# Hybrid SSD, short-convolution and gated-LRU layers with two convolutional FFNs

A Trainium2 kernel in Tile, and a series of changes to it. Each change is traced through the code, then its result is given.

Activations lie with features on the 128 partitions and 1092 token columns in the free dimension, and `product` and `seven` take operands split into high and low float32r parts and sum three matmuls for each term in PSUM. `chunks` adds an output projection into the eight residual tiles `XR`: for each chunk, except a last one whose `done` is a `Finish`, it takes weights with `out_weights` in two halves, one for p = 0 to 3 and one for p = 4 to 7, and after the last chunk's sum for tile m it calls `done(m)`. `Pairs` then builds the operands of `seven`, a product with seven block multiplications, and `Ready` is a stepwise generator that turns two `raw` weight tiles into `a2`, `a1`, `s31` and `s24` in `ring` slots. Tile orders conflicting reads and writes, and a tile waits at its first write until a slot of its tag is free: `raw` has 2, `wh` and `wl` have 4 each, `ring` has 8.

## The inputs

The reference program's inputs, by name, type and shape:

~~~text
x_prompt: float32 [1, 1024, 1024]
x_sample: float32 [1, 64, 1024]
state_ssd_conv: float32 [1, 3, 1536]
state_ssd: float32 [1, 16, 64, 128]
state_sconv: float32 [1, 2, 1024]
state_lru_conv: float32 [1, 3, 1024]
state_lru: float32 [1, 1024]
state_ffn_conv: float32 [2, 1, 2, 2816]
norm_mix: float32 [2, 1024]
norm_ffn: float32 [2, 1024]
norm_final: float32 [1024]
ab_w_in: float32 [1024, 5648]
ssd_conv_w: float32 [4, 1536]
ssd_conv_b: float32 [1536]
ssd_dt_bias: float32 [16]
ssd_a_log: float32 [16]
ssd_d: float32 [16]
ssd_norm: float32 [1024]
sc_conv_w: float32 [3, 1024]
sc_conv_b: float32 [1024]
ab_w_out: float32 [2048, 1024]
lru_w_in: float32 [1024, 2048]
lru_conv_w: float32 [4, 1024]
lru_conv_b: float32 [1024]
lru_wa: float32 [4, 256, 256]
lru_ba: float32 [4, 256]
lru_wx: float32 [4, 256, 256]
lru_bx: float32 [4, 256]
lru_lambda: float32 [1024]
lru_w_out: float32 [1024, 1024]
ffn_w_in: float32 [2, 1024, 5632]
ffn_conv_w: float32 [2, 3, 2816]
ffn_conv_b: float32 [2, 2816]
ffn_w_out: float32 [2, 2816, 1024]
~~~

## The kernel

This version passes the check below. Parts that the changes do not touch are left out, as marked.

~~~python
import numpy as np
import concourse.bacc as bacc
import concourse.bass as bass
import concourse.tile as tile
from concourse import mybir
from concourse.bass_utils import run_bass_kernel_spmd
F = mybir.dt.float32
R = mybir.dt.float32r
AF = mybir.ActivationFunctionType
OP = mybir.AluOpType
P = 128
D = 1024
KT = D // P
L = 1024
LS = 64
PAD = 4
S0 = L + PAD
T = S0 + LS
NB = 3
BL = T // NB
SB = 428
RB = T - 2 * SB
NCH = L // P
H = 16
FT = 22
EPS = 1e-6
CONVS = {"ssd": (12, 4), "sc": (8, 3), "lru": (8, 4), "ffn0": (FT, 3), "ffn1": (FT, 3)}
def columns():
    at, n = {}, 0
    for k in ("mix0", "mix1", "fn0", "fn1", "fin", "ssdn"):
        at[k] = n
        n += KT
    for k, (c, w) in CONVS.items():
        at[k + "_w"], at[k + "_b"], at[k + "_h"] = n, n + c * w, n + c * (w + 1)
        n += c * (2 * w)
    for k, c in (("ba", 8), ("bx", 8), ("lam", 8), ("st", 8), ("dsk", 8), ("dtb", 1), ("alog", 1)):
        at[k] = n
        n += c
    return at, n
AT, NPAR = columns()
def b3(t):
    return t[:, 0:T].rearrange("p (b n) -> p b n", b=NB)
def program(nc, tc, a, ctx):
    V, S, G, TE = nc.vector, nc.scalar, nc.gpsimd, nc.tensor
    const = ctx.enter_context(tc.tile_pool(name="const", bufs=1))
    sl = ctx.enter_context(tc.tile_pool(name="sl", bufs=1))
    wp = ctx.enter_context(tc.tile_pool(name="wp", bufs=1))
    sm = ctx.enter_context(tc.tile_pool(name="sm", bufs=1))
    pm = ctx.enter_context(tc.tile_pool(name="pm", bufs=2, space=bass.MemoryType.PSUM))
    pa = ctx.enter_context(tc.tile_pool(name="pa", bufs=2, space=bass.MemoryType.PSUM))
    dram = ctx.enter_context(tc.tile_pool(name="dram", bufs=1, space=bass.MemoryType.DRAM))
    n_of = {}
    def slot(tag, bufs, dt=F, cols=T):
        n_of[tag] = n_of.get(tag, 0) + 1
        full = 3 * SB if tag == "x2" else cols
        return sl.tile([P, full], dt, tag=tag, bufs=bufs, name=f"{tag}{n_of[tag]}")[:, 0:cols]
    def x0(dt=R, cols=T):
        return slot("x0", 8, dt, cols)
    def x1(dt=R, cols=T):
        return slot("x1", 8, dt, cols)
    def x2(dt=R, cols=T):
        return slot("x2", 8, dt, cols)
    def xr(dt=F, cols=T):
        return x2(dt, cols)
    def ring(dt=F, cols=T):
        return slot("ring", 8, dt, cols)
    def wk(cols=T):
        return slot("wk", 5, F, cols)
    def conv_buffer():
        return slot("wk", 5, F, T + PAD)
    def small(shape, tag, bufs=1, dt=F):
        n_of[tag] = n_of.get(tag, 0) + 1
        return sm.tile(shape, dt, tag=tag, bufs=bufs, name=f"{tag}{n_of[tag]}")
    def psum():
        n_of["pm"] = n_of.get("pm", 0) + 1
        return pm.tile([P, NB, 512], F, tag="pm", name=f"pm{n_of['pm']}")
    def aux():
        n_of["pa"] = n_of.get("pa", 0) + 1
        return pa.tile([P, 4, P], F, tag="pa", name=f"pa{n_of['pa']}")
    def scratch(name, shape):
        return dram.tile(shape, F, name=name, tag=name)
    par = const.tile([P, NPAR], F, name="par")
    nc.scalar.dma_start(par, a["par"])
    idm = const.tile([P, 2, P], F, name="idm")
    nc.scalar.dma_start(idm, a["idm"])
    ident, tri = idm[:, 0], idm[:, 1]
    ones = const.tile([P, P], F, name="ones")
    G.memset(ones, 1.0)
    eps = const.tile([P, 1], F, name="eps")
    G.memset(eps, EPS)
    def col(key, i=0, n=1, rows=P):
        return par[0:rows, AT[key] + i:AT[key] + i + n]
    half = CONVS["ssd"][0] * (CONVS["ssd"][1] + 1)
    V.tensor_scalar_mul(col("ssd_w", 0, half), col("ssd_w", 0, half), 0.5)
    V.tensor_scalar_mul(col("ba", 0, 16), col("ba", 0, 16), 0.5)
    keep = {k: const.tile([P, n, 2, w - 1], F, name="keep_" + k) for k, (n, w) in CONVS.items()}
    keep_lru = const.tile([P, 8, 2], F, name="keep_lru")
    def weights(src):
        out = []
        n = n_of["w"] = n_of.get("w", 0) + 1
        raws = wp.tile([P, 1024], F, tag="raw", bufs=2, name=f"raw{n}")
        nc.sync.dma_start(raws, src)
        for i in range(2):
            n = n_of["w"] = n_of.get("w", 0) + 1
            raw = raws[:, i * 512:(i + 1) * 512]
            h = wp.tile([P, 512], R, tag="wh", bufs=4, name=f"wh{n}")
            l = wp.tile([P, 512], R, tag="wl", bufs=4, name=f"wl{n}")
# ... lines 108 to 111 left out
    def piece(w, j):
        at = slice(j % 4 * P, (j % 4 + 1) * P)
        return w[j // 4][0][:, at], w[j // 4][1][:, at]
    between, ticks = [], {"n": 0}
    def step():
        if between:
            try:
                next(between[0])
            except StopIteration:
                between.pop(0)
    def tick():
        ticks["n"] += 1
        if ticks["n"] % 2 == 0 or len(between) > 1:
            step()
    def rest():
        while between:
            step()
    def product(ps, terms):
        n = len(terms) * 3
        i = 0
        for (wh, wl), (xh, xl) in terms:
            for w, x in ((wh, xh), (wl, xh), (wh, xl)):
                for b in range(NB):
                    TE.matmul(ps[:, b, 0:BL], w, x[:, b * BL:(b + 1) * BL], start=i == 0, stop=i == n - 1)
                i += 1
            tick()
    ahead, split_last = {}, {}
    def prefetch(key):
        ahead[key] = weights(a[key[0]][key[1:]])
    def project(key, xs):
        if key not in ahead:
            prefetch(key)
        w = ahead.pop(key)
        ps = psum()
        product(ps, [(piece(w, k), xs[k]) for k in range(KT)])
        return ps[:, :, 0:BL]
    def split(src, make):
        h, l = make(R), make(R)
        S.activation(h, src, AF.Copy)
        V.tensor_sub(l, src, h.bitcast(F))
        return h, l
    def split_scaled(src, scale):
        h, l = x0(R), x1(R)
        S.activation(h, src, AF.Copy, scale=scale)
        split_last[0] = V.scalar_tensor_tensor(l, src, scale, h.bitcast(F), op0=OP.mult, op1=OP.subtract).ins
        return h, l
    def sum_square(ss, src, first):
        if first:
            S.activation(ss, src, AF.Square)
        else:
            sq = wk()
            S.activation(sq, src, AF.Square)
            V.tensor_add(ss, ss, sq)
    def rms(ss, width, more=None):
        v, r, out = wk(), wk(), ss if more is None else more
        for b in range(NB):
            at = slice(b * BL, (b + 1) * BL)
            ps = aux().rearrange("p a b -> p (a b)")[:, 0:BL]
            TE.matmul(ps, ones, ss[:, at], start=True, stop=more is None)
            if more is not None:
                TE.matmul(ps, ones, more[:, at], start=False, stop=True)
            rstd(ps, v[:, at], r[:, at], out[:, at], width)
        return out
    def rstd(sums, v, r, out, width):
        S.activation(r, sums, AF.Abs_reciprocal_sqrt, bias=eps, scale=1.0 / width)
        V.tensor_scalar(v, sums, 1.0 / width, EPS, op0=OP.mult, op1=OP.add)
        S.activation(out, r, AF.Square)
        V.scalar_tensor_tensor(out, out, -0.5, v, op0=OP.mult, op1=OP.mult)
        V.scalar_tensor_tensor(out, out, 1.5, r, op0=OP.add, op1=OP.mult)
    def history(cb, kind, i):
        n = CONVS[kind][1] - 1
        G.memset(cb[:, 0:PAD], 0.0)
        G.tensor_copy(cb[:, PAD + S0 - n:PAD + S0], col(kind + "_h", i * n, n))
    def conv(cb, kind, i, out):
        w = CONVS[kind][1]
        history(cb, kind, i)
        G.tensor_copy(keep[kind][:, i, 0], cb[:, PAD + L - w + 1:PAD + L])
        G.tensor_copy(keep[kind][:, i, 1], cb[:, PAD + T - w + 1:PAD + T])
        at = PAD - w + 1
        S.activation(out, cb[:, at:at + T], AF.Identity, bias=col(kind + "_b", i), scale=col(kind + "_w", i * w))
        for k in range(1, w):
            V.scalar_tensor_tensor(out, cb[:, at + k:at + k + T], col(kind + "_w", i * w + k), out, op0=OP.mult, op1=OP.add)
    def softplus(x, tmp1, tmp2):
# ... lines 195 to 206 left out
        V.scalar_tensor_tensor(x, x, 0.0, ln, op0=OP.max, op1=OP.add)
    class Next:
        order = range(KT)
        ss = None
        def __init__(self, XR, key, spill=None):
            self.XR, self.key, self.xs, self.spill = XR, key, [], spill
        def operands(self, m):
            self.xs.append(split_scaled(self.XR[m], col(self.key, m)))
        def __call__(self, m):
            self.operands(m)
            if self.spill is not None:
                nc.gpsimd.dma_start(self.spill[m], self.XR[m])
            if self.ss is None:
                self.ss, self.n = [slot("ss", 2), slot("ss", 2)], 0
            if self.n < 2:
                S.activation(self.ss[self.n], self.XR[m], AF.Square)
            else:
                sq = wk()
                S.activation(sq, self.XR[m], AF.Square)
                nc.gpsimd.dma_start(self.ss[self.n % 2], sq, accum_op=OP.add)
            self.n += 1
        def rs(self):
            return rms(self.ss[0], D, self.ss[1])
    HK = KT // 2
    B = [slice(0, SB), slice(SB, 2 * SB), slice(2 * SB, T)]
    PLACE = {"b21": (0, B[0]), "b22": (0, B[1]), "k1": (0, B[2]), "t3": (1, B[0]), "t4": (1, B[1]), "k0": (1, B[2]),
             "t1": (2, B[0]), "t2": (2, B[1]), "b11": (2, slice(2 * SB, 3 * SB))}
    class Pairs(Next):
        order = [m for k in range(HK) for m in (k, k + HK)]
        def operands(self, m):
            if m < HK:
                return
            r0, r1 = self.XR[m - HK], self.XR[m]
            w0, w1 = col(self.key, m - HK), col(self.key, m)
            both = slice(0, 2 * SB)
            ta, tb = wk(), wk()
            t1, t2, t3, t4 = ta[:, B[0]], ta[:, B[1]], tb[:, B[0]], tb[:, B[1]]
            h, l = zip(*[(x(R), x(R)) for x in (x0, x1, lambda dt: x2(dt, 3 * SB))])
            def scaled(i, to, x, w, at):
                S.activation(h[i][:, to], x[:, at], AF.Copy, scale=w)
                V.scalar_tensor_tensor(l[i][:, to], x[:, at], w, h[i][:, to].bitcast(F), op0=OP.mult, op1=OP.subtract)
            def plain(i, t):
                S.activation(h[i][:, both], t[:, both], AF.Copy)
                V.tensor_sub(l[i][:, both], t[:, both], h[i][:, both].bitcast(F))
            scaled(0, slice(0, T), r1, w1, slice(0, T))
            S.activation(t4, r0[:, B[0]], AF.Copy, scale=w0)
            V.scalar_tensor_tensor(t1, r0[:, B[1]], w0, t4, op0=OP.mult, op1=OP.subtract)
            V.scalar_tensor_tensor(t2, r1[:, B[1]], w1, t1, op0=OP.mult, op1=OP.subtract)
            V.tensor_sub(t3, t2, t4)
            V.scalar_tensor_tensor(t4, r1[:, B[0]], w1, t2, op0=OP.mult, op1=OP.subtract)
            scaled(1, B[2], r0, w0, B[2])
            scaled(2, slice(2 * SB, 3 * SB), r0, w0, B[0])
            plain(2, ta)
            plain(1, tb)
            self.xs.append((h, l))
            if len(self.xs) > 2:
                self.first.step()
        def part(self, name, k):
            i, at = PLACE[name]
            h, l = self.xs[k]
            return h[i][:, at], l[i][:, at]
    class Ready:
        def __init__(self, key0, key1, swap=False):
            self.w, self.swap = {}, swap
            self.raws = []
            for key in (key0, key1):
                n = n_of["w"] = n_of.get("w", 0) + 1
                raw = wp.tile([P, 1024], F, tag="raw", bufs=2, name=f"raw{n}")
                nc.sync.dma_start(raw, a[key[0]][key[1:]])
                self.raws.append(raw)
            self.steps = self.make()
        def step(self):
            next(self.steps, None)
        def make(self):
            r0, r1 = self.raws
            lo, hi = slice(0, 512), slice(512, 1024)
            def place(name):
                self.w[name] = ring(R, 1024), ring(R, 1024)
            def ready(name, raw):
                h, l = self.w[name]
                S.activation(h, raw, AF.Copy)
                V.tensor_sub(l, raw, h.bitcast(F))
            place("a2")
            ready("a2", r1)
            V.tensor_add(r1[:, hi], r1[:, lo], r1[:, hi])
            V.tensor_sub(r1[:, lo], r0[:, lo], r1[:, lo])
            yield
            place("a1")
            ready("a1", r0)
            V.tensor_sub(r0[:, lo], r1[:, hi], r0[:, lo])
            V.tensor_sub(r0[:, hi], r0[:, hi], r0[:, lo])
            yield
            place("s24")
            place("s31")
            last = [("s24", r0), ("s31", r1)]
            if self.swap:
                last.reverse()
            ready(*last[0])
            yield
            ready(*last[1])
            yield
    def seven(ws, X, put, plain, end, nxt, mode="mid", rs=None):
        ta, tb = psum(), psum()
        pw, v1, v0 = ta[:, 0, 0:SB], ta[:, 1, 0:RB], ta[:, 2, 0:RB]
        px, py, pz = tb[:, 0, 0:SB], tb[:, 1, 0:SB], tb[:, 2, 0:SB]
        def mul(ps, w, half, name, start=True, ks=range(HK)):
            for k in ks:
                at = slice((half * HK + k) * P, (half * HK + k + 1) * P)
                wh, wl = ws.w[w][0][:, at], ws.w[w][1][:, at]
                xh, xl = X.part(name, k)
                for i, (wx, x) in enumerate(((wh, xh), (wl, xh), (wh, xl))):
                    TE.matmul(ps, wx, x, start=start and k == 0 and i == 0, stop=k == HK - 1 and i == 2, skip_group_check=True)
        def held(ps):
            n = n_of["cp"] = n_of.get("cp", 0) + 1
            t = wp.tile([P, 512], F, tag="wh", bufs=4, name=f"cp{n}")[:, 0:SB]
            S.activation(t, ps, AF.Copy)
            return t
        def V1():
            mul(v1, "a2", 0, "k0")
            mul(v1, "a2", 1, "k1", False)
        def V0():
            mul(v0, "a1", 0, "k0")
            mul(v0, "a1", 1, "k1", False)
        def W():
            mul(pw, "a2", 1, "t4")
        def Z1():
            mul(pz, "s31", 1, "t1")
        def Z2():
            mul(pz, "s24", 1, "b22", False)
        def X1():
            mul(px, "a1", 0, "b11")
        def X2():
            mul(px, "s24", 0, "t2", False)
        def X3():
            mul(px, "s31", 0, "t3", False)
        def Y():
            mul(py, "a1", 1, "b21")
        step = nxt.step if nxt is not None else lambda: None
        if mode == "mid":
            W()
# ... lines 347 to 362 left out
        elif mode == "first":
# ... lines 364 to 368 left out
            for k in range(HK):
                mul(px, "a1", 0, "b11", True, [k])
                mul(pz, "s31", 1, "t1", True, [k])
                mul(pw, "a2", 1, "t4", True, [k])
                mul(v1, "a2", 0, "k0", False, [k])
                mul(v0, "a1", 0, "k0", False, [k])
            p1 = held(px)
            p5 = held(pz)
# ... lines 377 to 390 left out
            W()
            p1 = held(px)
            X2()
            w = held(pw)
            V1()
            u2 = held(px)
            V0()
            plain(1, v1)
            Y()
            plain(0, v0)
            put(0, 0, py, p1)
            Z2()
        step()
        X3()
        put(0, 1, pz, u2)
        put(1, 0, px, w)
        put(1, 1, px, p5)
        step()
        end(0)
        end(1)
    def out_weights(w_out, i, n, half):
        out = []
        for q in range(0, n, 2):
            raw = wp.tile([P, 1024], F, tag="raw", bufs=2, name=f"rawo{n_of.setdefault('w', 0)}")
            n_of["w"] += 1
            for j in range(2):
                nc.sync.dma_start(raw[:, j * 512:(j + 1) * 512], w_out[i + q + j, :, half * 512:(half + 1) * 512])
            for j in range(2):
                k = n_of["w"] = n_of["w"] + 1
                h = wp.tile([P, 512], R, tag="wh", bufs=4, name=f"wh{k}")
                l = wp.tile([P, 512], R, tag="wl", bufs=4, name=f"wl{k}")
                S.activation(h, raw[:, j * 512:(j + 1) * 512], AF.Copy)
                V.tensor_sub(l, raw[:, j * 512:(j + 1) * 512], h.bitcast(F))
                out.append((h, l))
        return out
    def chunks(sizes, produce, w_out, XR, done, after, order=range(KT)):
        n, tiles = sum(sizes), []
        order = list(order)
        def until(i):
            while len(tiles) < min(i, n):
                tiles.append(produce(len(tiles)))
        i = 0
        for size in sizes:
            last = i + size == n
            until(i + size + 1)
            if last and isinstance(done, Finish):
                ws = [out_weights(w_out, i, size, half) for half in range(2)]
                done(tiles[i:], list(zip(*ws)))
                return
            ws = out_weights(w_out, i, size, 0)
            for p, m in enumerate(order):
                if p == KT // 2:
                    ws = out_weights(w_out, i, size, 1)
                    if last:
                        after()
                ps = psum()
                at = slice(p % 4 * P, (p % 4 + 1) * P)
                product(ps, [((h[:, at], l[:, at]), x) for (h, l), x in zip(ws, tiles[i:i + size])])
                V.tensor_add(b3(XR[m]), b3(XR[m]), ps[:, :, 0:BL])
                if last:
                    done(m)
            i += size
    class Finish:
        XR = None
        def __call__(self, xs, ws):
            finish(xs, ws, self.XR)
    w_in = "ab_in"
    xin, XGs = [], []
    for k in range(KT):
        t = xr()
        nc.sync.dma_start(t, a["x"][:, k])
        xin.append(t)
        XGs.append(split_scaled(t, col("mix0", k)))
        if k == 0:
            raw_dt = wp.tile([P, 512], F, tag="raw", bufs=2, name="raw_dt")[:, 0:3 * H * KT].rearrange("p (k n) -> p k n", k=KT)
            w_dt = wp.tile([P, 512], R, tag="wh", bufs=4, name="w_dt")[:, 0:3 * H * KT].rearrange("p (k n) -> p k n", k=KT)
            nc.sync.dma_start(raw_dt, a["w_dt"])
            S.activation(w_dt, raw_dt, AF.Copy)
            V.tensor_sub(w_dt[:, :, 2 * H:], raw_dt[:, :, 2 * H:], w_dt[:, :, 0:H].bitcast(F))
        if k == 2:
            prefetch((w_in, 5))
    ss = slot("ss", 2)
    with tc.issue_after(split_last[0]):
        for k in range(KT):
            sum_square(ss, xin[k], k == 0)
    ps = psum()
    for k in range(KT):
        for i in range(2):
            for b in range(NB):
                TE.matmul(ps[0:3 * H, b, 0:BL], w_dt[:, k], XGs[k][i][:, b * BL:(b + 1) * BL], start=k + i == 0, stop=k + i == KT)
    dt16 = ring()
    S.activation(b3(dt16)[0:H], ps[0:H, :, 0:BL], AF.Copy)
    V.tensor_add(b3(dt16)[0:H], b3(dt16)[0:H], ps[32:32 + H, :, 0:BL])
    raw_z = wk()
    S.activation(b3(raw_z), project((w_in, 5), XGs), AF.Copy)
    prefetch((w_in, 0))
    prefetch((w_in, 1))
    RS = rms(ss, D)
    at_d = scratch("at_d", [H, T])
    al_d = scratch("al_d", [H, NCH + 1])
    t1, t2, t3, At, Mk = ring(), ring(), ring(), ring(), ring()
    r16 = slice(0, H)
    V.tensor_mul(dt16[r16], dt16[r16], RS[r16])
    V.tensor_scalar_add(dt16[r16], dt16[r16], col("dtb", rows=H))
    softplus.ln = t3[r16]
# ... lines 496 to 507 left out
    V.tensor_tensor_scan(At[r16], Mk[r16], t1[r16], 0.0, op0=OP.mult, op1=OP.add)
    nc.gpsimd.dma_start(at_d, At[r16])
    ends = small([H, NCH + 1], "ends")
    V.tensor_copy(ends[:, 0:NCH], At[r16, 0:L].rearrange("p (c n) -> p c n", n=P)[:, :, P - 1])
    V.tensor_copy(ends[:, NCH:], At[r16, T - 1:T])
    nc.gpsimd.dma_start(al_d, ends)
    cd = small([P, H, NCH + 1], "cd")
    nc.gpsimd.dma_start(cd, al_d.partition_broadcast(P))
    at_t = small([P, NCH + 1, H], "at_t")
    dt_t = small([P, NCH + 1, H], "dt_t")
    dd_t = small([P, NCH + 1, H], "dd_t")
    def by_token():
        for _ in range(16):
            yield
        for src, dst in ((At, at_t), (dt16, dt_t)):
            pt = aux().rearrange("p a b -> p (a b)")
            G.memset(dst[LS:P, NCH], 0.0)
            for c in range(NCH):
                TE.transpose(pt[:, c * H:(c + 1) * H], src[r16, c * P:(c + 1) * P], ident[r16, r16])
            TE.transpose(pt[0:LS, NCH * H:(NCH + 1) * H], src[r16, S0:T], ident[r16, r16])
            S.activation(dst[:, 0:NCH].rearrange("p c h -> p (c h)"), pt[:, 0:NCH * H], AF.Copy)
            S.activation(dst[0:LS, NCH], pt[0:LS, NCH * H:(NCH + 1) * H], AF.Copy)
# ... lines 530 to 535 left out
    def silu_conv(i, ps, make):
        cb = conv_buffer()
        V.tensor_mul(b3(cb[:, PAD:]), ps, b3(RS))
        out = make()
        conv(cb, "ssd", i, out)
        S.activation(cb[:, 0:T], out, AF.Tanh)
        V.scalar_tensor_tensor(out, cb[:, 0:T], 1.0, out, op0=OP.add, op1=OP.mult)
        return out
    groups = {}
    def group_bc(g):
        bt = silu_conv(8 + g, project((w_in, 2 * g), XGs), xr)
        ct = silu_conv(10 + g, project((w_in, 1 + 2 * g), XGs), xr)
        return bt, ct
    def group_prepare(g, bt, ct):
# ... lines 550 to 552 left out
        for q in range(2):
            pq, pb = aux(), aux()
            for j in range(4):
                c = slice((4 * q + j) * P, (4 * q + j + 1) * P)
                TE.matmul(pq[:, j], bt[:, c], ct[:, c], start=True, stop=True)
                TE.transpose(pb[:, j], bt[:, c], ident)
            at = slice(4 * q * P, 4 * (q + 1) * P)
            V.tensor_mul(cb_m[:, at].rearrange("p (c n) -> p c n", n=P), pq, tri[:, None, :].to_broadcast([P, 4, P]))
            S.activation(btok[:, at].rearrange("p (c n) -> p c n", n=P), pb, AF.Copy)
            yield
        pq = aux()
        TE.matmul(pq[0:LS, 0, 0:LS], bt[:, S0:T], ct[:, S0:T], start=True, stop=True)
        TE.transpose(pq[0:LS, 1], bt[:, S0:T], ident)
        V.tensor_mul(cb_m[0:LS, S0:T], pq[0:LS, 0, 0:LS], tri[0:LS, 0:LS])
        S.activation(btok_s, pq[0:LS, 1], AF.Copy)
# ... lines 568 to 570 left out
    ssz = {}
    def heads(i, xs, zz):
        h0 = 2 * i
        Ra, Rb, Re = ring(), ring(), ring()
        nc.gpsimd.dma_start(Ra, at_d[h0:h0 + 1, :].to_broadcast([P, T]))
        nc.gpsimd.dma_start(Rb, at_d[h0 + 1:h0 + 2, :].to_broadcast([P, T]))
        nc.gpsimd.dma_start(Re[0:64], at_d[h0:h0 + 1, :].to_broadcast([64, T]))
        nc.gpsimd.dma_start(Re[64:P], at_d[h0 + 1:h0 + 2, :].to_broadcast([64, T]))
        st = small([P, P], "st", 1)
        nc.gpsimd.dma_start(st, a["state_ssd"][:, i])
        yield
        ct, cb_m, btok, btok_s = groups[i // 4]
        def by_head(t, n, c0, rows=P):
            return t[0:rows, c0:c0 + n, h0:h0 + 2].unsqueeze(3).to_broadcast([rows, n, 2, 64])
        def four(t):
            return t.rearrange("p c (h d) -> p c h d", h=2)
# ... lines 587 to 598 left out
        for q in range(2):
            pt = aux()
            for j in range(4):
                TE.transpose(pt[:, j], xs[:, (4 * q + j) * P:(4 * q + j + 1) * P], ident)
            V.tensor_mul(four(Xdv[:, 4 * q:4 * q + 4]), four(pt), by_head(dt_t, 4, 4 * q))
            V.tensor_mul(four(Xev[:, 4 * q:4 * q + 4]), four(pt), by_head(dd_t, 4, 4 * q))
            yield
        pt = aux()
        TE.transpose(pt[0:LS, 0], xs[:, S0:T], ident)
        V.tensor_mul(four(Xds[:, None, :]), four(pt[0:LS, 0:1]), by_head(dt_t, 1, NCH, LS))
        V.tensor_mul(four(Xes[:, None, :]), four(pt[0:LS, 0:1]), by_head(dd_t, 1, NCH, LS))
        yield
        Hs = ring(cols=L)
        for q in range(2):
            p_s = aux()
            for j in range(4):
                c = 4 * q + j
                TE.matmul(p_s[:, j], btok[:, c * P:(c + 1) * P], Xe[:, c * P:(c + 1) * P], start=True, stop=True)
            for j in range(4):
                c = 4 * q + j
# ... lines 619 to 625 left out
            yield
        nc.gpsimd.dma_start(a["o_p_ssd"][:, i], Hs[:, L - P:L])
        p_s = aux()
        TE.matmul(p_s[:, 0], btok_s, Xes, start=True, stop=True)
        Hn = small([P, P], "xes", 1)
        for k in range(2):
            V.scalar_tensor_tensor(Hn[:, 64 * k:64 * k + 64], st[:, 64 * k:64 * k + 64], cd[:, h0 + k, NCH:], p_s[:, 0, 64 * k:64 * k + 64], op0=OP.mult, op1=OP.add)
        nc.gpsimd.dma_start(a["o_s_ssd"][:, i], Hn)
        yield
        for q in range(3):
            pd = aux()
            n = 4 if q < 2 else 1
            for j in range(n):
                c = 4 * q + j
                for k, Rt in ((0, Ra), (1, Rb)):
                    if q < 2:
                        TE.matmul(pd[64 * k:64 * k + 64, j], Xd[:, c * P + 64 * k:c * P + 64 * k + 64], Rt[:, c * P:(c + 1) * P], start=True, stop=True)
                    else:
                        TE.matmul(pd[64 * k:64 * k + 64, 0, 0:LS], Xds[:, 64 * k:64 * k + 64], Rt[0:LS, S0:T], start=True, stop=True)
            at = slice(4 * q * P, 4 * (q + 1) * P) if q < 2 else slice(S0, T)
            out = xs[:, at].rearrange("p (c n) -> p c n", c=n)
            V.scalar_tensor_tensor(out, out, col("dsk", i), pd[:, 0:n, 0:P if q < 2 else LS], op0=OP.mult, op1=OP.add)
            yield
        for q in range(3):
            po = aux()
            cs = [c for c in range(4 * q, 4 * q + 4) if 0 < c < NCH]
            for c in cs:
                TE.matmul(po[:, c % 4], Hs[:, (c - 1) * P:c * P], ct[:, c * P:(c + 1) * P], start=True, stop=True)
            if q == 2:
                TE.matmul(po[:, 0, 0:LS], st, ct[:, S0:T], start=True, stop=True)
                V.tensor_mul(Re[:, S0:T], Re[:, S0:T], po[:, 0, 0:LS])
            else:
                r = Re[:, cs[0] * P:(cs[-1] + 1) * P].rearrange("p (c n) -> p c n", n=P)
                V.tensor_mul(r, r, po[:, cs[0] % 4:cs[-1] % 4 + 1])
            yield
        V.tensor_add(xs[:, P:T], xs[:, P:T], Re[:, P:T])
        V.scalar_tensor_tensor(zz, zz, 0.5, xs, op0=OP.mult, op1=OP.mult)
        nc.gpsimd.dma_start(yz_d[i], zz)
        if not ssz:
            ssz[0] = slot("ss", 2)
            sum_square(ssz[0], zz, True)
        else:
            sum_square(ssz[0], zz, False)
    def z_tile(i):
        if i == 0:
            zz = raw_z
            V.tensor_mul(zz, zz, RS)
        else:
            zz = wk()
            V.tensor_mul(b3(zz), project((w_in, 5 + 2 * i), XGs), b3(RS))
        t = wk()
        S.activation(t, zz, AF.Tanh, scale=0.5)
        V.scalar_tensor_tensor(zz, t, 1.0, zz, op0=OP.add, op1=OP.mult)
        return zz
    ysc_d = scratch("ysc_d", [KT, P, T])
    def short_conv(i, now):
# ... lines 682 to 692 left out
        V.tensor_mul(b3(t), ps, b3(t))
        nc.gpsimd.dma_start(ysc_d[i], t)
    z1 = z_tile(0)
    bc = group_bc(0)
    between.extend([by_token(), group_prepare(0, *bc)])
    for i in range(8):
        zz = z1
        z1 = z_tile(i + 1) if i < 7 else None
        xs = silu_conv(i, project((w_in, 4 + 2 * i), XGs), ring)
        if i == 3:
            bc = group_bc(1)
        now = heads(i, xs, zz)
        next(now)
        short_conv(i, [group_prepare(1, *bc), now] if i == 3 else [now])
    RS2 = {}
    def residual(src):
        out = []
        for m in Pairs.order:
            t = ring()
            nc.gpsimd.dma_start(t, src(m))
            out.append((m, t))
        return [t for _, t in sorted(out, key=lambda x: x[0])]
    XR = residual(lambda m: a["x"][:, m])
    def ab_tile(i):
        y = wk()
        if i < 8:
            nc.gpsimd.dma_start(y, ysc_d[i])
        else:
            nc.gpsimd.dma_start(y, yz_d[i - 8])
            V.scalar_tensor_tensor(y, y, col("ssdn", i - 8), RS2[0], op0=OP.mult, op1=OP.mult)
        if i == 6:
            rest()
            RS2[0] = rms(ssz[0], D)
        return split(y, x1 if i < 14 else x2)
    def ffn(layer, X, done, after):
# ... lines 728 to 731 left out
        def rs():
            state["rs"] = X.rs()
        def gate(p):
            cbs = [conv_buffer(), conv_buffer()]
            gs = []
            def put(m, b, ps, t):
                V.tensor_add(cbs[m][:, PAD + b * SB:PAD + (b + 1) * SB], ps, t)
            def end(m):
                RS = state["rs"]
                cb = cbs[m][:, PAD:]
                V.tensor_mul(cb[:, two], cb[:, two], RS[:, two])
                g = wk()
                conv(cbs[m], kind, 2 * p + m, g)
                S.activation(g, g, AF.Gelu_apprx_tanh)
                V.tensor_mul(g, g, RS)
                gs.append(g)
            def plain(m, ps):
                V.tensor_mul(cbs[m][:, PAD + 2 * SB:PAD + T], ps, state["rs"][:, B[2]])
            return (put, plain, end), gs
        def up(p, gs):
            us = [wk(), wk()]
            def put(m, b, ps, t):
                V.tensor_add(us[m][:, B[b]], ps, t)
            def end(m):
                V.tensor_mul(us[m][:, two], us[m][:, two], gs[m][:, two])
                nc.gpsimd.dma_start(h_d[2 * p + m], us[m])
            def plain(m, ps):
                V.tensor_mul(us[m][:, B[2]], ps, gs[m][:, B[2]])
            return put, plain, end
        groups = [(p, u) for p in range(FT // 2) for u in range(2)]
        def ready(g):
            p, u = g
            return Ready(*[("f_in", layer, 2 * (2 * p + m) + u) for m in range(2)])
        ws = X.first
        gs = None
        for n, (p, u) in enumerate(groups):
            nw = ready(groups[n + 1]) if n + 1 < len(groups) else None
            if u == 0:
                todo, gs = gate(p)
            else:
                todo = up(p, gs)
            seven(ws, X, *todo, nw, "first" if n == 0 else "last" if nw is None else "mid", rs)
            ws = nw
        XR = residual(lambda m: X.spill[m])
        done.XR = XR
        def h_tile(f):
            h = slot("ss", 2) if f == 1 else wk()
            nc.gpsimd.dma_start(h, h_d[f])
            return split(h, x2)
        chunks([2] * (FT // 2), h_tile, a["f_out"][layer], XR, done, after)
        return XR
    def first_weights(X, layer):
        def make():
            X.first = Ready(("f_in", layer, 0), ("f_in", layer, 2), True)
        return make
    nxt = Pairs(XR, "fn0", scratch("xa_d", [KT, P, T]))
    chunks([2] * 6 + [4], ab_tile, a["ab_out"], XR, nxt, first_weights(nxt, 0), Pairs.order)
    x_d = scratch("x_d", [KT, P, T])
    last, nxt = nxt, Next(None, "mix1", x_d)
    ffn(0, last, nxt, lambda: prefetch(("lru_in", 8)))
    XGs = nxt.xs
    sp = small([P, 8], "sp")
    u1, u2, u3 = small([P, 8], "u1"), small([P, 8], "u2"), small([P, 8], "u3")
# ... lines 795 to 817 left out
    def gate_tiles(hd):
        out = []
        for j in range(2):
            ps = project(("lru_in", 2 * hd + j), XGs)
            g = ring()
            V.tensor_mul(b3(g), ps, b3(state["rs"]))
            S.activation(g, g, AF.Gelu_apprx_tanh)
            out.append(g)
        return out
    def gates(hd, xb, sx, nx):
        ax = weights(a["lru_ax"][hd])
        def part(o):
            ps = psum()
            product(ps, [(piece(ax, 4 * k + o), sx[k]) for k in range(2)])
            return ps[:, :, 0:BL]
        us = []
        for j in range(2):
# ... lines 835 to 838 left out
            us.append((s, u))
        nsx = [split(t, ring) for t in nx] if nx else None
        gs = gate_tiles(hd)
        for j in range(2):
# ... lines 843 to 862 left out
            V.tensor_mul(gs[j], gs[j], s)
            nc.gpsimd.dma_start(hs_d[i], gs[j])
        return nsx
    xb = xb_tiles(0)
    sx = [split(t, ring) for t in xb]
    for hd in range(4):
        nx = xb_tiles(hd + 1) if hd < 3 else None
        sx = gates(hd, xb, sx, nx)
        xb = nx
    XR = residual(lambda m: x_d[m])
    def c_tile(i):
        g = wk()
        nc.gpsimd.dma_start(g, hs_d[i])
        return split(g, x1 if i < 6 else x2)
    nxt = Pairs(XR, "fn1", scratch("xb_d", [KT, P, T]))
    chunks([2, 2, 4], c_tile, a["lru_out"], XR, nxt, first_weights(nxt, 1), Pairs.order)
    def finish(xs, ws, XR):
        ss = slot("ss", 2)
        RS = slot("ss", 2)
        blocks = [slice(b * BL, (b + 1) * BL) for b in range(NB)]
        sqs, ys = [x0(F) for _ in range(KT)], [x1(F) for _ in range(KT)]
        def accumulate(b, ms):
            at = blocks[b]
            ps = psum()
            for j, m in enumerate(ms):
                i = 0
                for w, (xh, xl) in zip(ws, xs):
                    wh, wl = piece(w, m)
                    for wx, x in ((wh, xh), (wl, xh), (wh, xl)):
                        TE.matmul(ps[:, j, 0:BL], wx, x[:, at], start=i == 0, stop=i == 5)
                        i += 1
            for j, m in enumerate(ms):
# ... lines 895 to 898 left out
        def chain(b):
            at = blocks[b]
            pt = aux().rearrange("p a b -> p (a b)")[:, 0:BL]
            if b < NB - 1:
                TE.matmul(pt, ones, ss[:, at], start=True, stop=True)
            else:
                for m in range(KT):
                    TE.matmul(pt, ones, sqs[m][:, at], start=m == 0, stop=m == KT - 1)
            v, r = wk(), wk()
            rstd(pt, v[:, at], r[:, at], RS[:, at], D)
        def results(b):
            at = blocks[b]
            on_pool = (1, 4, 7) if b < NB - 1 else ()
            for m in on_pool:
                S.activation(ys[m][:, at], XR[m][:, at], AF.Copy, scale=col("fin", m))
            for m in range(KT):
                y = ys[m][:, at]
                if m in on_pool:
                    G.tensor_mul(y, y, RS[:, at])
                else:
                    V.scalar_tensor_tensor(y, XR[m][:, at], col("fin", m), RS[:, at], op0=OP.mult, op1=OP.mult)
                (nc.gpsimd if m in on_pool else nc.sync).dma_start(a["o_y"][:, m, at], y)
        thirds = (range(0, 3), range(3, 6), range(6, KT))
        for b in range(NB):
# ... lines 923 to 930 left out
        results(2)
    ffn(1, nxt, Finish(), None)
    for k in keep:
        nc.gpsimd.dma_start(a["o_keep_" + k], keep[k].rearrange("p a b c -> p (a b c)"))
    nc.gpsimd.dma_start(a["o_lru"], keep_lru.rearrange("p a b -> p (a b)"))
def tiles_of(w):
    m = w.shape[1] // P
    return np.ascontiguousarray(w.reshape(KT, P, m, P).transpose(2, 1, 0, 3).reshape(m, P, KT * P))
def by_partition(v):
    v = np.asarray(v)
    n = v.shape[-1] // P
    v = v.reshape(v.shape[:-1] + (n, P))
    return np.moveaxis(v, (-1, -2), (0, 1))
def layout(x):
# ... lines 945 to 950 left out
    def put(key, v):
        v = np.asarray(v).reshape(v.shape[0], -1)
        par[0:v.shape[0], AT[key]:AT[key] + v.shape[1]] = v
# ... lines 954 to 969 left out
    put("dsk", by_partition(np.repeat(x["ssd_d"], 64)))
    put("dtb", x["ssd_dt_bias"][:, None])
    put("alog", x["ssd_a_log"][:, None])
    out["par"] = par
    idm = np.zeros((P, 2, P), np.float32)
# ... lines 975 to 982 left out
    parts = []
    z, xs, bb, cc = tiles_of(w[:, 0:1024]), tiles_of(w[:, 1024:2048]), tiles_of(w[:, 2048:2304]), tiles_of(w[:, 2304:2560])
    gb, gc, sh = tiles_of(w[:, 2576:3600]), tiles_of(w[:, 3600:4624]), tiles_of(w[:, 4624:5648])
    parts.append(np.stack([bb, cc], 1).reshape(4, P, 1024))
    parts.append(np.stack([xs, z], 1).reshape(16, P, 1024))
    parts.append(np.stack([gc, sh, gb], 1).reshape(24, P, 1024))
    out["ab_in"] = np.concatenate(parts)
    wo = x["ab_w_out"].reshape(16, P, D)
    pairs = [m for k in range(KT // 2) for m in (k, k + KT // 2)]
    def paired(w):
        return np.ascontiguousarray(w.reshape(w.shape[0], P, KT, P)[:, :, pairs].reshape(w.shape))
# ... lines 994 to 1002 left out
OUTS = {"o_y": (P, KT, T), "o_p_ssd": (P, 8, P), "o_s_ssd": (P, 8, P), "o_lru": (P, 16)}
OUTS.update({"o_keep_" + k: (P, n * 2 * (w - 1)) for k, (n, w) in CONVS.items()})
def unlayout(r):
    y = np.ascontiguousarray(r["o_y"].transpose(2, 1, 0).reshape(T, D))
    def states(name):
        s = r["o_" + name].reshape(P, 16, 64)
        return np.ascontiguousarray(s.transpose(1, 2, 0))[None]
    def kept(k):
        n, w = CONVS[k]
        t = r["o_keep_" + k].reshape(P, n, 2, w - 1)
        return np.ascontiguousarray(t.transpose(2, 3, 1, 0).reshape(2, w - 1, n * P))
# ... lines 1014 to 1016 left out
    for s, ssd in ((0, states("p_ssd")), (1, states("s_ssd"))):
        seqs.append((kc[s:s + 1], ssd, ks[s:s + 1], kl[s:s + 1], lru[s], np.stack([f0[s:s + 1], f1[s:s + 1]])))
    return (y[None, 0:L], y[None, S0:T]) + seqs[0] + seqs[1]
def build(nc, arrays):
    from contextlib import ExitStack
    ap = {k: nc.dram_tensor(k, v.shape, F, kind="ExternalInput").ap() for k, v in arrays.items()}
    for k, s in OUTS.items():
        ap[k] = nc.dram_tensor(k, s, F, kind="ExternalOutput").ap()
    with tile.TileContext(nc) as tc, ExitStack() as ctx:
        program(nc, tc, ap, ctx)
def kernel(**inputs):
    arrays = layout(inputs)
    nc = bacc.Bacc("TRN2", target_bir_lowering=False, num_devices=1)
    build(nc, arrays)
    r = run_bass_kernel_spmd(nc, [arrays], core_ids=[0])
    return unlayout(r.results[0])
~~~

## The check

Each version is built for the chip and then run in the instruction-level simulator with its race detector on. The run must end, and the outputs must be finite and agree with the reference within bounds. A version can fail by a data race (a PSUM bank conflict among them), a semaphore race, a deadlock, NaN or inf, wrong values, a read of memory that it has not written, or a refusal by the build. The simulator fills memory that was never written with NaN and refuses most reads of bytes that still belong to an earlier tile. Tile gives a tile its slot at its first write; tiles of one tag take their slots in the order in which the code first writes them, while other ready work may be reordered; a deadlock over slots is found when the kernel is built.

## Change 1, to the kernel above

~~~diff
--- before.py
+++ after.py
@@ -259,7 +259,7 @@
             plain(2, ta)
             plain(1, tb)
             self.xs.append((h, l))
-            if len(self.xs) > 2:
+            if len(self.xs) > 1:
                 self.first.step()
         def part(self, name, k):
             i, at = PLACE[name]
@@ -438,11 +438,11 @@
                 done(tiles[i:], list(zip(*ws)))
                 return
             ws = out_weights(w_out, i, size, 0)
+            if last:
+                after()
             for p, m in enumerate(order):
                 if p == KT // 2:
                     ws = out_weights(w_out, i, size, 1)
-                    if last:
-                        after()
                 ps = psum()
                 at = slice(p % 4 * P, (p % 4 + 1) * P)
                 product(ps, [((h[:, at], l[:, at]), x) for (h, l), x in zip(ws, tiles[i:i + size])])
~~~

This change makes the `after()` call of a last chunk ahead of the loop over `order` instead of at `p == KT // 2`, and lets `Pairs.operands` call `self.first.step()` from the second pair on. Two things are to be checked: whether the two `raw` slots taken by `Ready` come free for the second `out_weights` without waiting on its products, and whether each `ring` slot `place` takes is released by `XR` in time.

`Ready` loads two `raw` tiles, and that tag has 2 slots. They are now first written ahead of the loop, so `out_weights(w_out, i, size, 1)` at p = 4 queues behind them. Steps fall at p = 3, 5 and 7. Step 1 splits `a2`, step 2 splits `a1` and still reads both tiles, and step 3 runs `ready("s31", r1)`, since `swap` is True; `ready("s24", r0)` follows it. Both slots stay taken until those two splits.

`residual` fills all 8 `ring` slots with `XR`. Products p = 0 to 3 use the first half's weights and free `XR[0]`, `XR[4]`, `XR[1]`, `XR[5]`. These 4 slots go to `a2` and `a1`, which the matmuls of `seven` hold until all four pairs exist.

The first `s31` tile therefore needs a slot of `XR[2]`, `XR[6]`, `XR[3]` or `XR[7]`. Those wait for the `V.tensor_add` of p = 4 to 7, their products wait for the second `out_weights`, its DMA waits for a `raw` slot, and both `raw` slots wait for `s31` and `s24`. Nothing in this circle can move.

Verdict: it deadlocks.

Result: the version deadlocked.

~~~text
DeadlockException: Deadlock detected!
Tile rawo176_6910 (needed by I-6911, InstDMACopy from kernel.py::417) is waiting for a slot of tag 'raw' of pool 'wp' (bufs=2); all of that tag's slots are held by raw175_6688, raw176_6690.
Tile ring77_7150 (needed by I-7152, InstActivation from kernel.py::287) is waiting for a slot of tag 'ring' of pool 'sl' (bufs=8); all of that tag's slots are held by ring67_5414, ring68_5416, ring69_5418, ring70_5420, ring71_6900, ring72_6901, ring73_7035, ring74_7036.
If the tiles on a line above must be live at the same time, raise bufs= for their tag or give some of them another tag.
  line 1030, in kernel: build(nc, arrays)
  line 1025, in build: with tile.TileContext(nc) as tc, ExitStack() as ctx:
~~~

## Change 2, to the kernel above

~~~diff
--- before.py
+++ after.py
@@ -259,7 +259,7 @@
             plain(2, ta)
             plain(1, tb)
             self.xs.append((h, l))
-            if len(self.xs) > 2:
+            if len(self.xs) > 1:
                 self.first.step()
         def part(self, name, k):
             i, at = PLACE[name]
@@ -438,6 +438,8 @@
                 done(tiles[i:], list(zip(*ws)))
                 return
             ws = out_weights(w_out, i, size, 0)
+            if last:
+                after()
             for p, m in enumerate(order):
                 if p == KT // 2:
                     ws = out_weights(w_out, i, size, 1)
~~~

This change adds an `after()` call ahead of the last chunk's loop, keeps the one at `p == KT // 2`, and starts `self.first.step()` at the second pair. Two things are to be checked: whether the `ring` slots of both `Ready` objects come free in the order of their first writes, and whether the `Ready` that `seven` reads has written `a2`, `a1`, `s24` and `s31` from its own unmodified `raw` tiles.

`XR` fills the 8 `ring` slots, and the tiles behind it are first written in this order: `a2` of the first `Ready` (2, at p = 3), then `a2` (2, at p = 5), `a1` (2, at p = 7), `s31` and `s24` (4) of the second. The first two take the slots of `XR[0]` and `XR[4]`, whose sums need only the first half's weights, and they have no reader beyond their own split, so they are released again. With the other six `XR` slots that covers the 8 tiles of the second `Ready`.

The first `Ready` gets one step. Its `raw` tiles are touched by their DMAs and that step alone, because `after()` at p = 4 rebinds `X.first`. Both slots pass to the second `out_weights` with no need of its products.

The step's in-place `V.tensor_add` and `V.tensor_sub` change that object's `r1` only. The second `Ready` has its own `raw` tiles, DMAs, dictionary `w` and a fresh `self.make()`. It gets steps at p = 5 and 7, as the kernel's single `Ready` did, and `ws = X.first` hands it to `seven`. In `ffn(0)` the added call makes `prefetch(("lru_in", 8))` run twice; `ahead` keeps only the second result, so no matmul reads the first one's `wh` and `wl` tiles, and they do not keep slots from the second half.

Verdict: it passes the check.

Result: the version passed the check.

## Change 3, on top of change 2

~~~diff
--- before.py
+++ after.py
@@ -259,7 +259,7 @@
             plain(2, ta)
             plain(1, tb)
             self.xs.append((h, l))
-            if len(self.xs) > 1:
+            if len(self.xs) > 2:
                 self.first.step()
         def part(self, name, k):
             i, at = PLACE[name]
~~~

This change makes `Pairs.operands` call `self.first.step()` from the third pair on instead of the second, with both `after()` calls of the last chunk kept. Two things are to be checked: whether the `raw` tiles of the first `Ready` release their slots to the second `out_weights` with no step taken, and whether the second `Ready` has every weight written before `seven` in mode `"first"` reads it.

`self.steps = self.make()` only creates a generator; its body runs when `step` calls `next`. `len(self.xs)` is 1 at p = 1 and 2 at p = 3, so neither exceeds 2 and the first `Ready` is never stepped. It takes no `ring` slot, and each of its two `raw` tiles has one accessor, its `nc.sync.dma_start`. When those loads end, both slots go to the two `raw` tiles of `out_weights(w_out, i, size, 1)`, which depends on no split and no product for them.

The `after()` at p = 4 then binds `X.first` to the second `Ready`. `len(self.xs)` is 3 at p = 5 and 4 at p = 7, so it gets two steps, which write `a2` and then `a1` before `ffn` is called. In the version it starts from the second `Ready` also got exactly these two, as the step at p = 3 went to the first. Steps three and four therefore come from untouched code. The `ring` slots of `XR[0]`, `XR[4]`, `XR[1]`, `XR[5]` serve `a2` and `a1`, and the other four serve `s31` and `s24`. Tile makes each matmul wait for the split it reads.

Verdict: it passes the check.

Result: the version passed the check.

## Change 4, on top of change 3

~~~diff
--- before.py
+++ after.py
@@ -443,8 +443,6 @@
             for p, m in enumerate(order):
                 if p == KT // 2:
                     ws = out_weights(w_out, i, size, 1)
-                    if last:
-                        after()
                 ps = psum()
                 at = slice(p % 4 * P, (p % 4 + 1) * P)
                 product(ps, [((h[:, at], l[:, at]), x) for (h, l), x in zip(ws, tiles[i:i + size])])
~~~

This change removes the `after()` call at `p == KT // 2`, so that the one ahead of the loop over `order` is the only one. Two things are to be checked: whether the second `out_weights` can get its `raw` slots without needing a `Ready` step that depends on its own products, and whether the `wh` and `wl` tiles of an early `prefetch(("lru_in", 8))` leave enough slots for that `out_weights`.

The one `Ready` is now made ahead of the loop, and its two DMAs take both `raw` slots before `out_weights(w_out, i, size, 1)` at p = 4. It is stepped at p = 5 (`a2`) and p = 7 (`a1`); `ready("s31", r1)` and then `ready("s24", r0)` come later still, so both slots are held until those splits.

They need `ring` slots, all 8 of which `XR` filled. Products p = 0 to 3 free four, of `XR[0]`, `XR[4]`, `XR[1]`, `XR[5]`; `a2` and `a1` take these and hold them for `seven`, which needs all four pairs. The other four slots are `XR[2]`, `XR[6]`, `XR[3]`, `XR[7]`, awaiting the sums of p = 4 to 7. Those sums need the second `out_weights`, it needs a `raw` slot, the `raw` slots need `s31` and `s24`, and `s31` needs one of those four `ring` slots. The circle is closed.

For `prefetch(("lru_in", 8))` the last chunk has size 2: the first half takes 2 `wh` and 2 `wl`, the prefetch 2 and 2. The first half's come free after p = 3, enough for the second half. That place holds, but the build stops at the circle.

Verdict: it deadlocks.

Result: the version deadlocked.

~~~text
DeadlockException: Deadlock detected!
Tile rawo176_6904 (needed by I-6905, InstDMACopy from kernel.py::417) is waiting for a slot of tag 'raw' of pool 'wp' (bufs=2); all of that tag's slots are held by raw175_6688, raw176_6690.
Tile ring77_7164 (needed by I-7166, InstActivation from kernel.py::287) is waiting for a slot of tag 'ring' of pool 'sl' (bufs=8); all of that tag's slots are held by ring67_5414, ring68_5416, ring69_5418, ring70_5420, ring71_7029, ring72_7030, ring73_7142, ring74_7143.
If the tiles on a line above must be live at the same time, raise bufs= for their tag or give some of them another tag.
  line 1030, in kernel: build(nc, arrays)
  line 1025, in build: with tile.TileContext(nc) as tc, ExitStack() as ctx:
~~~
